# A change to a kernel

A Trainium2 kernel in raw Bass for eight cores. Each change is traced through the code before it is run; then its result is given, and at the end why.

## The inputs

From the reference program:

~~~python
D_MODEL = 1024
BATCH = 1
SEQ = 256
DEPTH = 1
MIX_WIDTH = D_MODEL
FOURIER_WIDTH = D_MODEL // 4
FOURIER_GROUPS = 4
FOURIER_GROUP_DIM = FOURIER_WIDTH // FOURIER_GROUPS
ATTN_WIDTH = MIX_WIDTH - FOURIER_WIDTH
HEAD_DIM = 64
ATTN_HEADS = ATTN_WIDTH // HEAD_DIM
IN_PROJ_WIDTH = FOURIER_WIDTH + 3 * ATTN_WIDTH
DILATED_BRANCHES = ((128, 1), (512, 4), (2048, 16))
Q_BLOCK = 128
ROPE_THETA = 10000.0
NEG_INF = -1e30
PEER_N_KEYS = 128
PEER_N_EXPERTS = PEER_N_KEYS * PEER_N_KEYS
PEER_HEADS = 8
PEER_KEY_DIM = 128
PEER_HALF = PEER_KEY_DIM // 2
PEER_TOPK = 16
TOKEN_CHUNK = 128
LN_EPS = 1e-5
DEEPNORM_ALPHA = (2.0 * DEPTH) ** 0.25
DEEPNORM_BETA = (8.0 * DEPTH) ** -0.25
kernel_name = "hymba_fnet_longnet_peer_encoder"
_drawn_inputs = setup_inputs
def setup_inputs(seed: int = 0) -> dict:
    key = jax.random.key(seed)
    ks = jax.random.split(key, 18)
    d = D_MODEL
    x = _normal(ks[0], (BATCH, SEQ, d), 1.0)
    c = _normal(ks[1], (BATCH, d), 1.0)
    positions = (jnp.arange(SEQ, dtype=jnp.int32)[None, :]
                 + jax.random.randint(ks[2], (BATCH, 1), 0, 1024, dtype=jnp.int32))
    w_ada = _normal(ks[3], (DEPTH, d, 6 * d), 0.2 * d ** -0.5)
    b_ada = _normal(ks[4], (DEPTH, 6 * d), 0.01)
    w_in = _normal(ks[5], (DEPTH, d, IN_PROJ_WIDTH), d ** -0.5)
    b_in = _normal(ks[6], (DEPTH, IN_PROJ_WIDTH), 0.01)
    w_fourier = _normal(ks[7], (DEPTH, FOURIER_GROUPS, FOURIER_GROUP_DIM, FOURIER_GROUP_DIM), FOURIER_GROUP_DIM ** -0.5)
    w_out = _normal(ks[8], (DEPTH, MIX_WIDTH, d), DEEPNORM_BETA * MIX_WIDTH ** -0.5)
    b_out = _normal(ks[9], (DEPTH, d), 0.01)
    ln1_gain = 1.0 + _normal(ks[10], (DEPTH, d), 0.02)
    ln1_bias = _normal(ks[11], (DEPTH, d), 0.02)
    w_peer_q = _normal(ks[12], (DEPTH, d, PEER_HEADS * PEER_KEY_DIM), d ** -0.5)
    peer_subkeys = _normal(ks[13], (DEPTH, PEER_HEADS, 2, PEER_N_KEYS, PEER_HALF), PEER_HALF ** -0.5)
    peer_u = _normal(ks[14], (DEPTH, PEER_N_EXPERTS, d), d ** -0.5)
    peer_v = _normal(ks[15], (DEPTH, PEER_N_EXPERTS, d), DEEPNORM_BETA)
    ln2_gain = 1.0 + _normal(ks[16], (DEPTH, d), 0.02)
    ln2_bias = _normal(ks[17], (DEPTH, d), 0.02)
    return {"x": x, "c": c, "positions": positions,
            "w_ada": w_ada, "b_ada": b_ada, "w_in": w_in, "b_in": b_in,
            "w_fourier": w_fourier, "w_out": w_out, "b_out": b_out,
            "ln1_gain": ln1_gain, "ln1_bias": ln1_bias,
            "w_peer_q": w_peer_q, "peer_subkeys": peer_subkeys,
            "peer_u": peer_u, "peer_v": peer_v,
            "ln2_gain": ln2_gain, "ln2_bias": ln2_bias}
def setup_inputs(seed=0):
    import zlib
    import numpy as np
    out = dict(_drawn_inputs(seed))
    spreads = {}
    factors = {'b_in': 3.024, 'ln2_gain': 2.86, 'ln2_bias': 2.874}
    for name, (base, spread) in spreads.items():
        noise = np.random.default_rng([zlib.crc32(name.encode()), seed]).standard_normal(out[name].shape)
        drawn = base * np.exp(spread * noise) if base else spread * noise
        out[name] = __import__('jax').numpy.asarray(drawn.astype(out[name].dtype))
    for name, factor in factors.items():
        out[name] = (out[name] * factor).astype(out[name].dtype)
    return out
~~~

## The kernel

This version passes the check below. Parts that the changes do not touch are left out, as marked.

~~~python
import math
import numpy as np
import concourse.bass as bass
from concourse import mybir
from contextlib import ExitStack
NCORES = 8
D, S = 1024, 256
KD = D // 128
OWN = S // NCORES
NJ = 128 // OWN
QC = D // NJ
FW, AW, NH, HD = 256, 768, 12, 64
NI = NH // NJ
NEXP, NK, PH, TOPK = 16384, 128, 8, 16
ALPHA = 2.0 ** 0.25
EPS = 1e-5
HEAD = [[2 * j, (8, 10, 9, 11)[j], 2 * j + 1] for j in range(NJ)]
WK, WV, WQ, WF, WEND = 0, AW, 2 * AW, 3 * AW, 3 * AW + FW
T_IDENT, T_MASK, T_SEQ, T_SUM, T_SAME, T_FREQ, T_IOTA, T_GROUP, T_END = (
    0, 128, 384, 512, 576, 704, 736, 752, 756)
R_GAIN1, R_BIAS1, R_GAIN2, R_BIAS2, R_END = (n * QC for n in range(5))
R_GATE1, R_BOUT, R_GATE2, R_SPREAD = (n * QC for n in range(4))
R_OPEN_END = R_SPREAD + 128
M_C, M_SCALE1, M_SHIFT1, M_SCALE2, M_SHIFT2, M_VALUE, M_END = 0, 8, 16, 24, 32, 40, 46
SLOTS = 18
GATHERS = 2 * TOPK
HALF = TOPK // 2
LOW_DVE = 512
def peer_encoder(nc, x, xq, pos, small, rows, open_rows, in_bias, table, chan, ada1, win, wmid, w_fourier, skt,
                 peer_u, peer_v, out):
    f32, f32r, i32, u32 = mybir.dt.float32, mybir.dt.float32r, mybir.dt.int32, mybir.dt.uint32
    ALU, ACT, AX = mybir.AluOpType, mybir.ActivationFunctionType, mybir.AxisListType
    with ExitStack() as ctx:
        base = (nc.sbuf_base + 63) // 64 * 64
        top = [0]
        def at(name, word, n, dt=f32):
            return nc.alloc_sbuf_tensor_at(name, [128, n], dt, offset=base + 4 * word)
        def new(name, n, dt=f32):
            top[0] += (n + 7) // 8 * 8
            return at(name, top[0] - (n + 7) // 8 * 8, n, dt)
        def sem(name):
            return ctx.enter_context(nc.semaphore(name))
        SLOT = [9216 * (n // 2) + 4096 * (n % 2) for n in range(8)]
        top[0] = 36864
        piece = [at(f"slot{n}", SLOT[n], 4096 + 1024 * (n % 2)) for n in range(8)]
        experts = at("experts", SLOT[4], SLOTS * D)
        STAGE = SLOT[7]
        rows4 = at("rows4", STAGE, R_END + NI * HD)
        bias_row = at("bias_row", STAGE + 1216, AW + FW)
        wfd = at("wfd", STAGE + 2240, 256)
        chans = at("chans", STAGE + 2496, 256)
        win_hi = [at(f"win_hi{q}", SLOT[2 * q], 2 * 2 * AW, f32r) for q in range(4)]
        win_lo = [at(f"win_lo{q}", SLOT[2 * q + 1], 2 * WEND, f32r) for q in range(4)]
        R1, R2, R3 = top[0], top[0] + 2048, top[0] + 4096
        top[0] += 6144
        hn = at("hn", R1, 2048)
        keys = at("keys", R1, 2 * AW)
        skT = at("skT", R1, PH * NK)
        hnT = at("hnT", R2, KD * S)
        keyT = at("keyT", R2, 6 * S)
        hT_hi = at("hT_hi", R3, KD * S, f32r)
        hT_lo = at("hT_lo", R2, KD * S, f32r)
        vals = at("vals", R3, 2 * AW)
        h2x = at("h2x", R3, KD * 128)
        prob, probT = new("prob", NI * S), new("probT", NI * S)
        wsel = at("wsel", top[0] - 2 * NI * S, GATHERS * OWN)
        mod2 = at("mod2", top[0] - 2 * NI * S, 2 * QC)
        acc, rope_w = at("acc", top[0] - 2 * NI * S, 512), at("rope_w", top[0] - 2 * NI * S + 512, 192)
        rowq, row_open = new("rowq", R_END), new("row_open", R_OPEN_END)
        xqs, x1, gate1, gate2, tq, hq = (new(n, QC) for n in ("xqs", "x1", "gate1", "gate2", "tq", "hq"))
        ht = at("ht", top[0] - 5 * QC, 2 * 2 * S)
        qr = at("qr", top[0] - 5 * QC, 2 * NI * HD)
        gtn, gt = new("gtn", KD * 64), new("gt", KD * 64)
        subs = at("subs", top[0] - 1024, 512)
        cands = at("cands", top[0] - 512, 512)
        mixT, h2T, qpT = new("mixT", KD * OWN), new("h2T", KD * OWN), new("qpT", 2 * 128)
        wcs = new("wcs", 512)
        qz = new("qz", NH * OWN)
        const = new("const", T_END)
        smalls = new("smalls", M_END)
        ones = new("ones", 128)
        csil, csilr = new("csil", 8), new("csilr", KD * OWN)
        modc, modc2 = new("modc", 16), new("modc2", 16)
        poss, posf = new("poss", 3, i32), new("posf", 3)
        rope_t = new("rope_t", 96)
        rope_cs = new("rope_cs", 192)
        stat, stat4 = new("stat", 16), new("stat4", 6 * NJ)
        eps = new("eps", 2)
        smax, ssum = new("smax", 6), new("ssum", 6)
        zt = new("zt", 128)
        subx = at("subx", R2, 512)
        candx = at("candx", R2 + 512, 256)
        onehot = at("onehot", R2 + 768, 256)
        cand8 = at("cand8", R2 + 1024, 64)
        sv, tv = new("sv", 64), new("tv", 32)
        si, tpos = new("si", 64, u32), new("tpos", 32, u32)
        sif, places = new("sif", 64), new("places", 16, u32)
        key_id, ids = new("key_id", 16), new("ids", 32, i32)
        gate, gsum, dots, act_w = new("gate", 32), new("gsum", 4), new("dots", 32), new("act_w", 32)
        assert base + 4 * top[0] <= 229376, top[0]
        PS = ctx.enter_context(nc.psum_tensor("PS", [128, 4096], f32))
        SCORE, PROBT = (7, 2, 5), (4, 1, 3)
        FLIP = (2, 5, 6, 7)
        SUB = ((0, 6), (1, 7))
        def bank(n, a=0, b=512):
            return PS[:, 512 * n + a:512 * n + b]
        group4 = const[:, T_GROUP:T_GROUP + NJ]
        stat_own, stat_quads = (a.rearrange("p (j b) -> p j b", j=NJ) for a in (stat4[:, :], bank(5, 0, 6 * NJ)))
        ident = const[:, T_IDENT:T_IDENT + 128]
        mask = const[:, T_MASK:T_MASK + S]
        seq = const[:, T_SEQ:T_SEQ + 128].rearrange("p (t n) -> p t n", t=2)
        seq_sum = const[:, T_SUM:T_SUM + 64]
        same_token = const[:, T_SAME:T_SAME + 128]
        sel4 = row_open[0:4, R_SPREAD:R_OPEN_END]
        own = const[:, T_SAME:T_SAME + OWN]
        freq = const[:, T_FREQ:T_FREQ + 32]
        iota16 = const[:, T_IOTA:T_IOTA + 16]
        hn3 = hn[:, :].rearrange("p (t d) -> p t d", t=2)
        hnT3 = hnT[:, :].rearrange("p (k t) -> p k t", k=KD)
        ht4 = ht[:, :].rearrange("p (b k t) -> p b k t", b=2, k=2)
# ... lines 121 to 127 left out
        keys3 = keys[:, :].rearrange("p (t n) -> p t n", t=2)
        keyT3 = keyT[:, :].rearrange("p (n t) -> p n t", n=6)
        vals3 = vals[:, :].rearrange("p (t n) -> p t n", t=2)
        prob3 = prob[:, :].rearrange("p (i k) -> p i k", i=NI)
        probT4 = probT[:, :].rearrange("p (i k q) -> p i k q", i=NI, k=2)
        mixT3 = mixT[:, :].rearrange("p (k t) -> p k t", k=KD)
        h2T4 = h2T[:, :].rearrange("p (b j t) -> p b j t", b=2, j=NJ)
        qz3 = qz[:, :].rearrange("p (i n) -> p i n", i=NI)
        wcs4 = wcs[:, :].rearrange("p (n c m) -> p n c m", n=2, c=2)
        wfd3 = wfd[:, :].rearrange("p (n m) -> p n m", n=2)
        skT3 = skT[:, :].rearrange("p (h k) -> p h k", h=PH)
        rope_cs4 = rope_cs[:, :].rearrange("p (a t f) -> p a t f", a=2, t=3)
        rope_w4 = rope_w[:, :].rearrange("p (a t f) -> p a t f", a=2, t=3)
        subs4 = subs[:, :].rearrange("p (s b k) -> p s b k", s=2, b=2)
        wsel3 = wsel[:, :].rearrange("p (n t) -> p n t", n=GATHERS)
        def row(n):
            return rowq[:, n:n + QC]
        def expert(n):
            return experts[:, n % SLOTS * D:(n % SLOTS + 1) * D]
        def expert_in(eng, n):
            eng.wait_ge(in_expert[n % SLOTS], 16 * (n // SLOTS + 1))
        ADA, WIN = [0, 2, 4, 6], [1, 3, 5, 7]
        OUT, GATE1, SCALE2, SHIFT2, GATE2, PEERQ = 8, 10, 12, 14, 16, 18
        ada3 = [piece[n][:, :].rearrange("p (k n) -> p k n", k=KD) for n in ADA]
        win3 = [piece[n][:, :].rearrange("p (k n) -> p k n", k=2) for n in WIN]
        def mid3(n):
            return piece[n % 8][:, 0:4096].rearrange("p (k n) -> p k n", k=4)
        in_small, in_x, in_table, in_rows, in_open, in_stage = (
            sem("in_small"), [sem("in_x0"), sem("in_x1")], sem("in_table"), sem("in_rows"),
            sem("in_open"), sem("in_stage"))
        in_wf, in_xq, in_sk, in_bias_row = sem("in_wf"), sem("in_xq"), sem("in_sk"), sem("in_bias_row")
        in_piece = [sem(f"in_piece{n}") for n in range(20)]
        in_half = [sem(f"in_half{n}") for n in range(5)]
        in_expert = [sem(f"in_expert{n}") for n in range(SLOTS)]
        stored = sem("stored")
        wf_zero, ones_ok, qz_zero, csil_ok, csilr_ok = (
            sem("wf_zero"), sem("ones_ok"), sem("qz_zero"), sem("csil_ok"), sem("csilr_ok"))
        pe_rows, rows_ok, hn_ok, pe_hnT, hnT_ok = (
            sem("pe_rows"), sem("rows_ok"), sem("hn_ok"), sem("pe_hnT"), sem("hnT_ok"))
        pe_gt, gtn_ok, pe_wcs, wcs_ok = sem("pe_gt"), sem("gtn_ok"), sem("pe_wcs"), sem("wcs_ok")
        whi_ok, wlo_dve, wlo_pool, hth_ok, htl_ok = (
            sem("whi_ok"), sem("wlo_dve"), sem("wlo_pool"), sem("hth_ok"), sem("htl_ok"))
        var_ok, root_ok, ang_ok, sin_ok = sem("var_ok"), sem("root_ok"), sem("ang_ok"), sem("sin_ok")
        acc_ok, pe_mod, mod_ok, hT_dve, hT_act, gt_ok = (
            sem("acc_ok"), sem("pe_mod"), sem("mod_ok"), sem("hT_dve"), sem("hT_act"), sem("gt_ok"))
        pe_q, pe_k, pe_v, pe_win = sem("pe_q"), sem("pe_k"), sem("pe_v"), sem("pe_win")
        rope_q, rope_k, pe_qT, qz_ok, pe_kT, kT_dve, kT_act, v_ok, zt_ok = (
            sem("rope_q"), sem("rope_k"), sem("pe_qT"), sem("qz_ok"), sem("pe_kT"), sem("kT_dve"),
            sem("kT_act"), sem("v_ok"), sem("zt_ok"))
        pe_score, smax_ok, exp_ok, norm_ok, pe_pT, pT_ok = (
            sem("pe_score"), sem("smax_ok"), sem("exp_ok"), sem("norm_ok"), sem("pe_pT"), sem("pT_ok"))
        pe_av, pe_mixa, mixa_ok, mix_ok, pe_z = (
            sem("pe_av"), sem("pe_mixa"), sem("mixa_ok"), sem("mix_ok"), sem("pe_z"))
        pe_gate, pe_mod2, mod2_ok, pe_mod2T, modc2_ok = (
            sem("pe_gate"), sem("pe_mod2"), sem("mod2_ok"), sem("pe_mod2T"), sem("modc2_ok"))
        h2x_ok = sem("h2x_ok")
        ms_ok, pe_stats, hq_ok, pe_hqT, h2T_ok = (
            sem("ms_ok"), sem("pe_stats"), sem("hq_ok"), sem("pe_hqT"), sem("h2T_ok"))
        pe_q2, q2_ok, pe_qpT, qpT_ok, pe_sub, sub_ok, pe_hrep = (
            sem("pe_q2"), sem("q2_ok"), sem("pe_qpT"), sem("qpT_ok"), sem("pe_sub"), sem("sub_ok"), sem("pe_hrep"))
        ids_ok, topv_ok, gexp_ok, dot_ok, gelu_ok, wsel_ok, pe_y = (
            sem("ids_ok"), sem("topv_ok"), sem("gexp_ok"), sem("dot_ok"), sem("gelu_ok"), sem("wsel_ok"), sem("pe_y"))
        final_ok = sem("final_ok")
        dve_chain, topk_chain, pool_chain = sem("dve_chain"), sem("topk_chain"), sem("pool_chain")
        block = ctx.enter_context(nc.Block())
        @block.sync
        def _(sp):
            for t in range(2):
                sp.dma_start(hn3[:, t, :], x[t]).then_inc(in_x[t], 16)
            sp.dma_start(smalls[:, :], small).then_inc(in_small, 16)
            sp.dma_start(poss[:, :], pos).then_inc(in_small, 16)
            sp.dma_start(const[:, :], table).then_inc(in_table, 16)
            for n in (*range(16), PEERQ, PEERQ + 1, GATE2, GATE2 + 1):
                slot = piece[n % 8]
                if n == 7:
                    sp.wait_ge(pe_wcs, 1)
                if n in (8, 10, 12, 14):
                    sp.wait_ge(pe_win, (n - 8) // 2 + 1)
                if n == PEERQ:
                    sp.wait_ge(pe_gate, 1)
                if n == GATE2:
                    sp.wait_ge(pe_z, 1)
                if n in ADA:
                    sp.dma_start(slot[:, :], ada1[n // 2]).then_inc(in_piece[n], 16)
                elif n in WIN:
                    sp.dma_start(slot[:, 0:WEND], win[n // 2, :, 0:WEND]).then_inc(in_half[n // 2], 16)
                    sp.dma_start(slot[:, WEND:], win[n // 2, :, WEND:]).then_inc(in_piece[n], 16)
                elif n == PEERQ + 1:
                    sp.dma_start(slot[:, 0:2048], wmid[n - 8, :, 0:2048]).then_inc(in_half[4], 16)
                    sp.dma_start(slot[:, 2048:4096], wmid[n - 8, :, 2048:4096]).then_inc(in_piece[n], 16)
                else:
                    sp.dma_start(slot[:, 0:4096], wmid[n - 8]).then_inc(in_piece[n], 16)
                if n == PEERQ + 1:
                    sp.wait_ge(pe_kT, 4)
                    sp.dma_start(skT[:, :], skt).then_inc(in_sk, 16)
            sp.wait_ge(final_ok, 1)
            sp.dma_start(out, hq[:, :]).then_inc(stored, 16)
            sp.wait_ge(stored, 16)
        @block.gpsimd
        def _(pool):
            pool.memset(wfd[:, :], 0.0).then_inc(wf_zero, 1)
            pool.memset(qz[:, :], 0.0).then_inc(qz_zero, 1)
            pool.wait_ge(wf_zero, 1)
            for g in range(4):
                h0 = (g % 2) * 64
                pool.dma_start(wfd3[h0:h0 + 64, g // 2, h0:h0 + 64], w_fourier[g]).then_inc(in_wf, 16)
            count = [0]
            def link(ins):
                count[0] += 1
                ins.then_inc(pool_chain, 1)
                pool.wait_ge(pool_chain, count[0])
            pool.wait_ge(in_small, 32)
            pool.wait_ge(in_table, 16)
            link(pool.tensor_copy(posf[:, :], poss[:, :]))
            for t in range(3):
                for a in range(2):
                    last = pool.tensor_scalar(rope_w4[:, a, t, :], freq, posf[:, t:t + 1], None, ALU.mult)
            link(last)
            TURN = 2.0 * math.pi
            C1 = 6.28125
            C2 = float(np.float32(np.round((TURN - C1) * 2 ** 21) / 2 ** 21))
            C3 = float(np.float32(TURN - C1 - C2))
            ROUND = 12582912.0
            for a, lead in ((0, 0.25), (1, 0.0)):
                w, n = rope_w[:, 96 * a:96 * a + 96], rope_cs[:, 96 * a:96 * a + 96]
                link(pool.tensor_scalar(n, w, 1.0 / TURN, lead, ALU.mult, ALU.add))
                link(pool.tensor_scalar(n, n, ROUND, None, ALU.add))
                link(pool.tensor_scalar(n, n, ROUND, None, ALU.subtract))
                for part in (C1, C2, C3):
                    link(pool.tensor_scalar(rope_t[:, :], n, -part, None, ALU.mult))
                    link(pool.tensor_tensor(w, w, rope_t[:, :], ALU.add))
                if a == 0:
                    link(pool.tensor_scalar(w, w, math.pi / 2, None, ALU.add))
                lim = 3.1415925
                link(pool.tensor_scalar(w, w, -lim, lim, ALU.max, ALU.min))
            pool.tensor_copy(posf[:, :], poss[:, :]).then_inc(ang_ok, 1)
            for q in range(4):
                for kk in range(2):
                    pool.wait_ge(whi_ok, 2 * q + kk + 1)
                    c = slice(LOW_DVE, 2 * AW)
                    pool.tensor_tensor(lo3[q][:, kk, c], win3[q][:, kk, c], hi3[q][:, kk, c].bitcast(f32),
                                       ALU.subtract).then_inc(wlo_pool, 1)
            for n in range(2 * GATHERS):
                if n < GATHERS and n % HALF == 0:
                    pool.wait_ge(ids_ok, n // HALF + 1)
                before = n - SLOTS
                if before >= 0:
                    pool.wait_ge(*((dot_ok, before + 1) if before < GATHERS else (pe_y, before - GATHERS + 1)))
                r = n % GATHERS
                pool.indirect_dma_start(expert(n), None, peer_u if n < GATHERS else peer_v,
                                        bass.IndirectOffsetOnAxis(ap=ids[:, r:r + 1], axis=0))\
                    .then_inc(in_expert[n % SLOTS], 16)
        @block.scalar
        def _(act):
            act.dma_start(bias_row[0:1, :], in_bias).then_inc(in_bias_row, 16)
            act.dma_start(rows4[0:4, :], rows).then_inc(in_rows, 16)
            act.dma_start(row_open[0:4, :], open_rows).then_inc(in_open, 16)
            act.dma_start(chans[:, :], chan).then_inc(in_stage, 16)
            act.dma_start(xqs[:, :], xq).then_inc(in_xq, 16)
            act.wait_ge(in_small, 32)
            act.activation(csil[:, :], smalls[:, M_C:M_C + 8], ACT.Silu).then_inc(csil_ok, 1)
            roots = [0]
            def root():
                roots[0] += 1
                act.wait_ge(var_ok, roots[0])
                act.activation(stat[:, 14:15], stat[:, 13:14], ACT.Sqrt, bias=eps[:, 0:1]).then_inc(root_ok, 1)
            root()
            root()
            act.wait_ge(pe_rows, 1)
# ... lines 297 to 303 left out
            def upper_weights(q, kk):
                act.wait_ge(acc_ok, q + 1)
                act.wait_ge(*((in_half[q], 16) if kk == 0 else (in_piece[WIN[q]], 16)))
                act.activation(hi3[q][:, kk, :], win3[q][:, kk, 0:2 * AW], ACT.Copy).then_inc(whi_ok, 1)
# ... lines 308 to 326 left out
            act.wait_ge(pe_qT, 1)
            act.wait_ge(qz_zero, 1)
            act.activation(qz3[0:64, 0, :], bank(7, 0, 128)[0:64, :], ACT.Copy)
            act.activation(qz3[64:128, 1, 64:128], bank(7, 64, 128)[64:128, :], ACT.Copy)
# ... lines 331 to 361 left out
            act.wait_ge(pe_q2, 1)
            act.activation(tq[:, :], bank(2, 0, QC), ACT.Copy).then_inc(q2_ok, 1)
            act.wait_ge(pe_qpT, 1)
            act.activation(qpT[:, :], bank(4, 0, 256), ACT.Copy).then_inc(qpT_ok, 1)
# ... lines 366 to 380 left out
        def _(dve):
            count = {}
            def link(ins, signal=None):
                s = dve_chain if signal is None else signal
                count[id(s)] = count.get(id(s), 0) + 1
                ins.then_inc(s, 1)
                dve.wait_ge(s, count[id(s)])
            roots, means = [0], [0]
            def inverse_root():
                roots[0] += 1
                dve.wait_ge(root_ok, roots[0])
                link(dve.reciprocal(stat[:, 15:16], stat[:, 14:15]))
            def normalise_tile(t):
                for n in range(2):
                    link(dve.bn_stats(stat[:, 6 * n:6 * n + 6], hn3[:, t, 512 * n:512 * n + 512]))
                link(dve.bn_aggr(stat[:, 12:14], stat[:, 0:12].rearrange("p (a b) -> p a b", a=2)), var_ok)
                inverse_root()
                link(dve.tensor_scalar(hn3[:, t, :], hn3[:, t, :], stat[:, 12:13], stat[:, 15:16],
                                       ALU.subtract, ALU.mult), hn_ok)
            def quad_statistics(src):
                link(dve.bn_stats(stat[:, 0:6], src))
                link(dve.tensor_tensor(stat_own, stat[:, 0:6].unsqueeze(1).to_broadcast([128, NJ, 6]),
                                       group4.unsqueeze(2).to_broadcast([128, NJ, 6]), ALU.mult), ms_ok)
                means[0] += 1
                dve.wait_ge(pe_stats, means[0])
                link(dve.bn_aggr(stat[:, 12:14], stat_quads), var_ok)
            def weigh(q):
                dve.wait_ge(in_piece[ADA[q]], 16)
                if q >= 1:
                    dve.wait_ge(pe_mod, q)
                w = ada3[q]
                link(dve.tensor_scalar(acc[:, :], w[:, 0, :], csil[:, 0:1], None, ALU.mult))
                for k in range(1, KD):
                    link(dve.scalar_tensor_tensor(acc[:, :], w[:, k, :], csil[:, k:k + 1], acc[:, :],
                                                  ALU.mult, ALU.add), acc_ok if k == KD - 1 else None)
            def lower_weights(q, kk):
                dve.wait_ge(whi_ok, 2 * q + kk + 1)
                c = slice(0, LOW_DVE)
                dve.tensor_tensor(lo3[q][:, kk, c], win3[q][:, kk, c], hi3[q][:, kk, c].bitcast(f32),
                                  ALU.subtract).then_inc(wlo_dve, 1)
            def rotate(src, dst, tmp, n, t):
                s3, d3 = (a.rearrange("p (n two f) -> p n two f", two=2, f=32) for a in (src, dst))
                t3 = tmp.rearrange("p (n two f) -> p n two f", two=2, f=32)
                cs, sn = (rope_cs4[:, a, t, :].unsqueeze(1).to_broadcast([128, n, 32]) for a in range(2))
                dve.tensor_tensor(t3[:, :, 0, :], s3[:, :, 1, :], sn, ALU.mult)
                dve.tensor_tensor(t3[:, :, 1, :], s3[:, :, 0, :], sn, ALU.mult)
                dve.tensor_tensor(d3[:, :, 0, :], s3[:, :, 0, :], cs, ALU.mult)
                link(dve.tensor_tensor(d3[:, :, 1, :], s3[:, :, 1, :], cs, ALU.mult))
                link(dve.tensor_tensor(d3[:, :, 0, :], d3[:, :, 0, :], t3[:, :, 0, :], ALU.subtract))
                return dve.tensor_tensor(d3[:, :, 1, :], d3[:, :, 1, :], t3[:, :, 1, :], ALU.add)
            dve.memset(eps[:, :], EPS)
            link(dve.memset(ones[:, :], 1.0), ones_ok)
            for t in range(2):
                dve.wait_ge(in_x[t], 16)
                normalise_tile(t)
            dve.wait_ge(csil_ok, 1)
            dve.tensor_copy(csilr3, csil[:, :].unsqueeze(2).to_broadcast([128, KD, OWN])).then_inc(csilr_ok, 1)
            for q in range(4):
                weigh(q)
                dve.wait_ge(pe_mod, q + 1)
                k = 2 * q
                dve.scalar_tensor_tensor(modc[:, k:k + 2], bank(7, 4 * q, 4 * q + 2), 1.0,
                                         smalls[:, M_SCALE1 + k:M_SCALE1 + k + 2], ALU.add, ALU.add)
                link(dve.tensor_tensor(modc[:, 8 + k:10 + k], bank(7, 4 * q + 2, 4 * q + 4),
                                       smalls[:, M_SHIFT1 + k:M_SHIFT1 + k + 2], ALU.add), mod_ok)
                dve.wait_ge(hnT_ok, 4)
                if q >= 2:
# ... lines 448 to 478 left out
                dve.wait_ge(exp_ok, i + 1)
                link(dve.reciprocal(ssum[:, 3 + i:4 + i], ssum[:, i:i + 1]))
                dve.tensor_scalar(prob3[:, i, :], prob3[:, i, :], ssum[:, 3 + i:4 + i], None, ALU.mult)\
                    .then_inc(norm_ok, 1)
            dve.wait_ge(pe_av, 1)
            dve.tensor_tensor(mixT3[:, 2:8, :], bank(0, 0, 192).rearrange("p (k t) -> p k t", k=6),
                              smalls[:, M_VALUE:M_VALUE + 6].unsqueeze(2).to_broadcast([128, 6, OWN]),
                              ALU.add).then_inc(mix_ok, 1)
            dve.wait_ge(rows_ok, 1)
            dve.wait_ge(in_xq, 16)
            dve.wait_ge(pe_gate, 1)
            link(dve.tensor_scalar(gate1[:, :], bank(1, QC, 2 * QC), 1.0, None, ALU.add))
            dve.wait_ge(pe_z, 1)
            link(dve.tensor_tensor(hq[:, :], bank(5, QC, 2 * QC), gate1[:, :], ALU.mult))
            link(dve.scalar_tensor_tensor(x1[:, :], xqs[:, :], ALPHA, hq[:, :], ALU.mult, ALU.add))
            quad_statistics(x1[:, :])
            link(dve.scalar_tensor_tensor(x1[:, :], x1[:, :], stat[:, 12:13], row(R_GAIN1), ALU.subtract, ALU.mult))
            inverse_root()
            link(dve.scalar_tensor_tensor(x1[:, :], x1[:, :], stat[:, 15:16], row(R_BIAS1), ALU.mult, ALU.add))
            quad_statistics(x1[:, :])
            inverse_root()
            link(dve.tensor_scalar(hq[:, :], x1[:, :], stat[:, 12:13], stat[:, 15:16], ALU.subtract, ALU.mult), hq_ok)
            dve.wait_ge(pe_mod2T, 1)
            col = bank(7, 0, 512)[:, 0:512].rearrange("p (m b j t) -> p m b j t", m=2, b=2, j=NJ)
            m2 = modc2[:, :].rearrange("p (m b j) -> p m b j", m=2, b=2)
            sm = smalls[:, M_SCALE2:M_SCALE2 + 16].rearrange("p (m b j) -> p m b j", m=2, b=2)
            dve.scalar_tensor_tensor(m2[:, 0], col[:, 0, :, :, 0], 1.0, sm[:, 0], ALU.add, ALU.add)
            link(dve.tensor_tensor(m2[:, 1], col[:, 1, :, :, 0], sm[:, 1], ALU.add), modc2_ok)
# ... lines 507 to 512 left out
            def signal(ins):
                done[0] += 1
                ins.then_inc(topk_chain, 1)
                return done[0]
            def each(op, lists, after):
                n = []
                for a, one in enumerate(lists):
                    if after:
                        dve.wait_ge(topk_chain, after[a])
                    n.append(signal(op(*one)))
                return n
            def first8(lists):
                n = each(lambda v, x, best, where: dve.max(best[:, 0:8], v), lists, None)
                n = each(lambda v, x, best, where: dve.max_index(where[:, 0:8], best[:, 0:8], v), lists, n)
                dve.wait_ge(topk_chain, n[-1])
            def next8(lists):
                n = each(lambda v, x, best, where: dve.match_replace(x, best[:, 0:8], v, -3.0e38), lists, None)
                n = each(lambda v, x, best, where: dve.max(best[:, 8:16], x), lists, n)
                n = each(lambda v, x, best, where: dve.max_index(where[:, 8:16], best[:, 8:16], x), lists, n)
                dve.wait_ge(topk_chain, n[-1])
            def sums(b, cand, width):
                n0 = 32 * b
                c3 = cand.rearrange("p (a b) -> p a b", a=width)
                link(dve.tensor_tensor(c3, sv[:, n0:n0 + width].unsqueeze(2).to_broadcast([128, width, width]),
                                       sv[:, n0 + 16:n0 + 16 + width].unsqueeze(1).to_broadcast([128, width, width]),
                                       ALU.add))
# ... lines 539 to 576 left out
            def weights(b):
                dve.wait_ge(gelu_ok, b + 1)
                r = slice(16 * b, 16 * b + 16)
                link(dve.tensor_tensor(act_w[:, r], act_w[:, r], gate[:, r], ALU.mult))
                dve.tensor_tensor(wsel3[:, r, :], act_w[:, r].unsqueeze(2).to_broadcast([128, TOPK, OWN]),
                                  own.unsqueeze(1).to_broadcast([128, TOPK, OWN]), ALU.mult).then_inc(wsel_ok, 1)
# ... lines 583 to 592 left out
            link(dve.tensor_scalar(gate2[:, :], bank(3, 0, QC), 1.0, None, ALU.add))
            link(dve.tensor_scalar(x1[:, :], x1[:, :], ALPHA, None, ALU.mult))
            dve.wait_ge(pe_y, GATHERS)
            link(dve.tensor_tensor(hq[:, :], bank(2, 0, QC), gate2[:, :], ALU.mult))
            link(dve.tensor_tensor(x1[:, :], x1[:, :], hq[:, :], ALU.add))
            quad_statistics(x1[:, :])
            link(dve.scalar_tensor_tensor(x1[:, :], x1[:, :], stat[:, 12:13], row(R_GAIN2), ALU.subtract, ALU.mult))
            inverse_root()
            dve.scalar_tensor_tensor(hq[:, :], x1[:, :], stat[:, 15:16], row(R_BIAS2), ALU.mult, ALU.add)\
                .then_inc(final_ok, 1)
        @block.tensor
        def _(pe):
            mm = pe.matmul
            def flip(dst, src):
                return pe.transpose(dst, src, ident)
            def quad(n, a=0, j=0):
                return PS[32 * j:32 * j + 32, 512 * n + a:512 * n + a + QC]
            pe.wait_ge(ones_ok, 1)
            pe.wait_ge(in_bias_row, 16)
            for t in range(2):
                for n in range(0, AW, 512):
                    e = min(n + 512, AW)
                    mm(PS[:, 1536 * t + n:1536 * t + e], ones[0:1, :], bias_row[0:1, n:e], start=True, stop=False,
                       skip_group_check=True)
            pe.wait_ge(in_table, 16)
            pe.wait_ge(in_rows, 16)
            pe.wait_ge(in_open, 16)
            for n in range(0, R_END, 512):
                last = mm(PS[:, 3072 + n:3072 + n + 512], sel4, rows4[0:4, n:n + 512], start=True, stop=True)
            last.then_inc(pe_rows, 1)
            for t in range(2):
                pe.wait_ge(hn_ok, t + 1)
                for k in range(KD):
                    if t == 0 and k == 4:
                        pe.wait_ge(rows_ok, 1)
                    last = flip(bank(FLIP[k // 2], (k % 2) * S + t * 128, (k % 2) * S + t * 128 + 128),
                                hn3[:, t, 128 * k:128 * k + 128])
                    if t == 1 and k % 2 == 1:
                        last.then_inc(pe_hnT, 1)
            pe.wait_ge(hnT_ok, 4)
            mm(bank(6, 0, NI * HD), sel4, rows4[0:4, R_END:R_END + NI * HD], start=True, stop=False,
               skip_group_check=True)
            for n in range(2):
                mm(bank(6, 192 + 64 * n, 256 + 64 * n), bias_row[0:1, AW + 128 * n:AW + 128 * n + 128],
                   const[0:1, T_SUM:T_SUM + 64], start=False, stop=False, skip_group_check=True)
            pe.wait_ge(in_wf, 64)
            pe.wait_ge(in_stage, 16)
            for n in range(2):
                for c in range(2):
                    last = mm(bank(5, 256 * n + 128 * c, 256 * n + 128 * c + 128), chans[:, 128 * c:128 * c + 128],
                              wfd3[:, n, :], start=True, stop=True)
            last.then_inc(pe_wcs, 1)
            def mod_columns(q):
                pe.wait_ge(acc_ok, q + 1)
                for a in range(4):
                    last = mm(bank(7, 4 * q + a, 4 * q + a + 1), acc[:, 128 * a:128 * a + 128], ones[:, 0:1],
                              start=True, stop=True)
                last.then_inc(pe_mod, 1)
            mod_columns(0)
            for k in range(KD):
                for t in range(2):
                    last = mm(bank(2, 64 * k, 64 * k + 64), hn3[:, t, 128 * k:128 * k + 128], seq[:, t, :],
                              start=t == 0, stop=t == 1)
            last.then_inc(pe_gt, 1)
            for q in range(4):
                w, end = win3[q], q == 3
                def tokens(kk, ns):
                    for t in range(2):
                        for n in ns:
                            tok, c = slice(128 * t, 128 * t + 128), slice(512 * n, 512 * n + 512)
                            k = 2 * q + kk
                            products = ((hT_hi3, hi3[q]), (hT_hi3, lo3[q]), (hT_lo3, hi3[q]))
                            for i, (h, weights) in enumerate(products):
                                last = mm(bank(3 * t + n), h[:, k, tok], weights[:, kk, c],
                                          start=n == 2 and k == 0 and i == 0, stop=k == KD - 1 and i == 2,
                                          skip_group_check=True)
                    return last
# ... lines 670 to 720 left out
            def by_cond(k):
                return csilr3[:, k, :]
            def key_pairs(pairs, b, tiles):
                for n in pairs:
                    for t in tiles:
                        last = flip(bank(b, (n % 2) * S + 128 * t, (n % 2) * S + 128 * t + 128),
                                    keys3[:, t, 128 * n:128 * n + 128])
                last.then_inc(pe_kT, 1)
            pe.wait_ge(rope_k, 1)
            key_pairs((0, 1), 0, (0,))
            pe.wait_ge(csilr_ok, 1)
            pe.wait_ge(v_ok, 1)
            quad_product(GATE1, by_cond, 1, QC, None, R_GATE1, chunks=range(4))
# ... lines 734 to 774 left out
            def stats_of_quads(n):
                pe.wait_ge(ms_ok, n)
                mm(stat_quads, same_token, stat_own, start=True, stop=True).then_inc(pe_stats, 1)
# ... lines 778 to 804 left out
            pe.wait_ge(qpT_ok, 1)
            pe.wait_ge(in_sk, 16)
            for b in range(2):
                for s in range(2):
# ... lines 809 to 828 left out
            stats_of_quads(3)
def constant_table(core):
    tab = np.zeros((128, T_END), np.float64)
    p = np.arange(128)
    tab[:, T_IDENT:T_IDENT + 128] = np.eye(128)
    token = (OWN * core + np.arange(S)) % S
    own = OWN * core + p % OWN
    off = token[None, :] - own[:, None]
    n = np.zeros(off.shape)
    for window, dil in ((128, 1), (512, 4), (2048, 16)):
        n += (off % dil == 0) & (np.abs(off) <= window // 2)
    tab[:, T_MASK:T_MASK + S] = np.where(n > 0, np.log(np.maximum(n, 1)), -1e30) * HD ** 0.5
    ang = 2 * np.pi * ((token[:, None] * (OWN * core + np.arange(OWN))[None, :]) % S) / S
    both = np.concatenate([np.cos(ang), -np.sin(ang)], 1) / math.sqrt(S * HD)
    tab[:, T_SEQ:T_SEQ + 128] = both.reshape(2, 128, 64).transpose(1, 0, 2).reshape(128, 128)
    tab[:, T_SUM:T_SUM + 64] = both.sum(0)[None, :]
    same = p[:, None] % OWN == p[None, :] % OWN
    tab[:, T_SAME:T_SAME + 128] = same
    tab[:, T_GROUP:T_GROUP + NJ] = p[:, None] // OWN == np.arange(NJ)[None, :]
    tab[:, T_FREQ:T_FREQ + 32] = (np.float32(10000.0) ** (-np.arange(32, dtype=np.float32) / np.float32(32)))
    tab[:, T_IOTA:T_IOTA + 16] = np.arange(16)
    return tab.astype(np.float32)
def channel_table():
    tab = np.zeros((128, 256), np.float64)
    c = np.arange(64)
    ang = 2 * np.pi * (np.outer(c, c) % 64) / 64
    for k, m in enumerate((np.cos(ang), np.sin(ang))):
        for g in range(2):
            tab[64 * g:64 * g + 64, 128 * k + 64 * g:128 * k + 64 * g + 64] = m
    return tab.astype(np.float32)
def kernel(x, c, positions, w_ada, b_ada, w_in, b_in, w_fourier, w_out, b_out, ln1_gain, ln1_bias, w_peer_q,
# ... lines 860 to 863 left out
        peer_subkeys, peer_u, peer_v, ln2_gain, ln2_bias = (
            np.asarray(a) for a in (x, c, positions, w_ada, b_ada, w_in, b_in, w_fourier, w_out, b_out, ln1_gain,
                                    ln1_bias, w_peer_q, peer_subkeys, peer_u, peer_v, ln2_gain, ln2_bias))
    ada, bada, bin_ = w_ada[0], b_ada[0], b_in[0]
    def columns(v):
        return v.reshape(KD, 128).T
    def pairs(v):
        return v.reshape(NJ, 2, 128).transpose(2, 1, 0).reshape(128, KD)
    small = np.ascontiguousarray(np.concatenate(
        [columns(c[0]), columns(bada[D:2 * D]), columns(bada[0:D]), pairs(bada[4 * D:5 * D]),
         pairs(bada[3 * D:4 * D]), bin_[FW + 2 * AW:].reshape(6, 128).T], 1))
    heads = np.array(HEAD).reshape(-1)
    q_order = FW + (heads[:, None] * HD + np.arange(HD)[None, :]).reshape(-1)
    rows = np.ascontiguousarray(np.concatenate(
        [v.reshape(NJ, QC) for v in (ln1_gain[0], ln1_bias[0], ln2_gain[0], ln2_bias[0])] +
        [bin_[q_order].reshape(NJ, NI * HD)], 1))
    spread = np.float32(np.arange(NJ)[:, None] == np.arange(128)[None, :] // OWN)
    open_rows = np.ascontiguousarray(np.concatenate(
        [v.reshape(NJ, QC) for v in (bada[2 * D:3 * D], b_out[0], bada[5 * D:6 * D])] + [spread], 1))
    in_bias = np.ascontiguousarray(np.concatenate([bin_[FW + AW:FW + 2 * AW], bin_[0:FW]])[None, :])
    order = np.concatenate([np.arange(FW + AW, FW + 3 * AW), q_order, np.arange(FW)])
    win = np.ascontiguousarray(w_in[0][:, order].reshape(4, 2, 128, WEND).transpose(0, 2, 1, 3)).reshape(4, 128, -1)
    first = np.concatenate([ada[:, D:2 * D].reshape(D, 4, QC), ada[:, 0:D].reshape(D, 4, QC)], 2)
    ada1 = np.ascontiguousarray(first.reshape(KD, 128, 4, 2 * QC).transpose(2, 1, 0, 3)).reshape(4, 128, -1)
    mats = [w_out[0], ada[:, 2 * D:3 * D], ada[:, 4 * D:5 * D], ada[:, 3 * D:4 * D], ada[:, 5 * D:6 * D], w_peer_q[0]]
    wmid = np.ascontiguousarray(np.stack(mats).reshape(6, 2, 4, 128, D).transpose(0, 1, 3, 2, 4)).reshape(12, 128, -1)
    skt = np.ascontiguousarray(peer_subkeys[0].transpose(1, 3, 0, 2)).reshape(128, PH * NK)
    shared = {"small": small, "rows": rows, "open_rows": open_rows, "in_bias": in_bias, "chan": channel_table(),
              "ada1": ada1, "win": win, "wmid": wmid, "w_fourier": np.ascontiguousarray(w_fourier[0]), "skt": skt,
              "peer_u": np.ascontiguousarray(peer_u[0]), "peer_v": np.ascontiguousarray(peer_v[0])}
    in_maps = []
    for core in range(NCORES):
        token = (OWN * core + np.arange(S)) % S
        own = slice(OWN * core, OWN * core + OWN)
        xr = np.ascontiguousarray(x[0][token].reshape(2, 128, D))
        xq = np.ascontiguousarray(x[0, own].reshape(OWN, NJ, QC).transpose(1, 0, 2)).reshape(128, QC)
        pos = np.ascontiguousarray(np.concatenate(
            [positions[0][token].reshape(2, 128).T, np.tile(positions[0, own], NJ)[:, None]], 1))
        in_maps.append({"x": xr, "xq": xq, "pos": pos, "table": constant_table(core), **shared})
    nc = bacc.Bacc("TRN2", target_bir_lowering=False, num_devices=NCORES)
    names = ["x", "xq", "pos", "small", "rows", "open_rows", "in_bias", "table", "chan", "ada1", "win", "wmid",
             "w_fourier", "skt", "peer_u", "peer_v"]
    args = [nc.dram_tensor(n, in_maps[0][n].shape, mybir.dt.from_np(in_maps[0][n].dtype), kind="ExternalInput").ap()
            for n in names]
    out = nc.dram_tensor("out", (128, QC), mybir.dt.float32, kind="ExternalOutput").ap()
    peer_encoder(nc, *args, out)
    r = run_bass_kernel_spmd(nc, in_maps, core_ids=list(range(NCORES)))
    parts = [r.results[n]["out"].reshape(NJ, OWN, QC).transpose(1, 0, 2).reshape(OWN, D) for n in range(NCORES)]
    return np.concatenate(parts, 0)[None]
~~~

## The check

Each version is built for the chip and then run in the instruction-level simulator with its race detector on. The run must end, and the outputs must be finite and agree with the reference within bounds. A version can fail by a data race, a semaphore race, a deadlock, NaN or inf, wrong values, a read of memory that it has not written, or a refusal by the build. The simulator fills memory that was never written with NaN and refuses most reads of bytes that still belong to an earlier tile.

## Change 1, to the kernel above

~~~diff
--- before.py
+++ after.py
@@ -22,11 +22,12 @@
 R_GATE1, R_BOUT, R_GATE2, R_SPREAD = (n * QC for n in range(4))
 R_OPEN_END = R_SPREAD + 128
 M_C, M_SCALE1, M_SHIFT1, M_SCALE2, M_SHIFT2, M_VALUE, M_END = 0, 8, 16, 24, 32, 40, 46
+K_TABLE, K_SMALL, K_POS, K_XQ, K_END = 0, T_END + 4, T_END + M_END + 6, T_END + M_END + 14, T_END + M_END + 14 + QC
 SLOTS = 18
 GATHERS = 2 * TOPK
 HALF = TOPK // 2
 LOW_DVE = 512
-def peer_encoder(nc, x, xq, pos, small, rows, open_rows, in_bias, table, chan, ada1, win, wmid, w_fourier, skt,
+def peer_encoder(nc, x, pack, rows, open_rows, in_bias, chan, ada1, win, wmid, skt,
                  peer_u, peer_v, out):
     f32, f32r, i32, u32 = mybir.dt.float32, mybir.dt.float32r, mybir.dt.int32, mybir.dt.uint32
     ALU, ACT, AX = mybir.AluOpType, mybir.ActivationFunctionType, mybir.AxisListType
@@ -47,8 +48,8 @@
         STAGE = SLOT[7]
         rows4 = at("rows4", STAGE, R_END + NI * HD)
         bias_row = at("bias_row", STAGE + 1216, AW + FW)
-        wfd = at("wfd", STAGE + 2240, 256)
-        chans = at("chans", STAGE + 2496, 256)
+        wf_chan = at("wf_chan", STAGE + 2240, 512)
+        wfd, chans = wf_chan[:, 0:256], wf_chan[:, 256:512]
         win_hi = [at(f"win_hi{q}", SLOT[2 * q], 2 * 2 * AW, f32r) for q in range(4)]
         win_lo = [at(f"win_lo{q}", SLOT[2 * q + 1], 2 * WEND, f32r) for q in range(4)]
         R1, R2, R3 = top[0], top[0] + 2048, top[0] + 4096
@@ -67,7 +68,7 @@
         mod2 = at("mod2", top[0] - 2 * NI * S, 2 * QC)
         acc, rope_w = at("acc", top[0] - 2 * NI * S, 512), at("rope_w", top[0] - 2 * NI * S + 512, 192)
         rowq, row_open = new("rowq", R_END), new("row_open", R_OPEN_END)
-        xqs, x1, gate1, gate2, tq, hq = (new(n, QC) for n in ("xqs", "x1", "gate1", "gate2", "tq", "hq"))
+        x1, gate1, gate2, tq, hq = (new(n, QC) for n in ("x1", "gate1", "gate2", "tq", "hq"))
         ht = at("ht", top[0] - 5 * QC, 2 * 2 * S)
         qr = at("qr", top[0] - 5 * QC, 2 * NI * HD)
         gtn, gt = new("gtn", KD * 64), new("gt", KD * 64)
@@ -76,12 +77,13 @@
         mixT, h2T, qpT = new("mixT", KD * OWN), new("h2T", KD * OWN), new("qpT", 2 * 128)
         wcs = new("wcs", 512)
         qz = new("qz", NH * OWN)
-        const = new("const", T_END)
-        smalls = new("smalls", M_END)
+        packed = new("packed", K_END)
+        const, smalls = packed[:, K_TABLE:K_TABLE + T_END], packed[:, K_SMALL:K_SMALL + M_END]
+        poss, xqs = packed[:, K_POS:K_POS + 3].bitcast(i32), packed[:, K_XQ:K_XQ + QC]
         ones = new("ones", 128)
         csil, csilr = new("csil", 8), new("csilr", KD * OWN)
         modc, modc2 = new("modc", 16), new("modc2", 16)
-        poss, posf = new("poss", 3, i32), new("posf", 3)
+        posf = new("posf", 3)
         rope_t = new("rope_t", 96)
         rope_cs = new("rope_cs", 192)
         stat, stat4 = new("stat", 16), new("stat4", 6 * NJ)
@@ -134,7 +136,7 @@
         h2T4 = h2T[:, :].rearrange("p (b j t) -> p b j t", b=2, j=NJ)
         qz3 = qz[:, :].rearrange("p (i n) -> p i n", i=NI)
         wcs4 = wcs[:, :].rearrange("p (n c m) -> p n c m", n=2, c=2)
-        wfd3 = wfd[:, :].rearrange("p (n m) -> p n m", n=2)
+        wfd3 = wfd.rearrange("p (n m) -> p n m", n=2)
         skT3 = skT[:, :].rearrange("p (h k) -> p h k", h=PH)
         rope_cs4 = rope_cs[:, :].rearrange("p (a t f) -> p a t f", a=2, t=3)
         rope_w4 = rope_w[:, :].rearrange("p (a t f) -> p a t f", a=2, t=3)
@@ -152,16 +154,14 @@
         win3 = [piece[n][:, :].rearrange("p (k n) -> p k n", k=2) for n in WIN]
         def mid3(n):
             return piece[n % 8][:, 0:4096].rearrange("p (k n) -> p k n", k=4)
-        in_small, in_x, in_table, in_rows, in_open, in_stage = (
-            sem("in_small"), [sem("in_x0"), sem("in_x1")], sem("in_table"), sem("in_rows"),
-            sem("in_open"), sem("in_stage"))
-        in_wf, in_xq, in_sk, in_bias_row = sem("in_wf"), sem("in_xq"), sem("in_sk"), sem("in_bias_row")
+        in_x, in_pack, in_rows, in_open, in_stage = (
+            sem("in_x"), sem("in_pack"), sem("in_rows"), sem("in_open"), sem("in_stage"))
+        in_sk, in_bias_row = sem("in_sk"), sem("in_bias_row")
         in_piece = [sem(f"in_piece{n}") for n in range(20)]
         in_half = [sem(f"in_half{n}") for n in range(5)]
         in_expert = [sem(f"in_expert{n}") for n in range(SLOTS)]
         stored = sem("stored")
-        wf_zero, ones_ok, qz_zero, csil_ok, csilr_ok = (
-            sem("wf_zero"), sem("ones_ok"), sem("qz_zero"), sem("csil_ok"), sem("csilr_ok"))
+        ones_ok, qz_zero, csil_ok, csilr_ok = sem("ones_ok"), sem("qz_zero"), sem("csil_ok"), sem("csilr_ok")
         pe_rows, rows_ok, hn_ok, pe_hnT, hnT_ok = (
             sem("pe_rows"), sem("rows_ok"), sem("hn_ok"), sem("pe_hnT"), sem("hnT_ok"))
         pe_gt, gtn_ok, pe_wcs, wcs_ok = sem("pe_gt"), sem("gtn_ok"), sem("pe_wcs"), sem("wcs_ok")
@@ -192,11 +192,8 @@
         block = ctx.enter_context(nc.Block())
         @block.sync
         def _(sp):
-            for t in range(2):
-                sp.dma_start(hn3[:, t, :], x[t]).then_inc(in_x[t], 16)
-            sp.dma_start(smalls[:, :], small).then_inc(in_small, 16)
-            sp.dma_start(poss[:, :], pos).then_inc(in_small, 16)
-            sp.dma_start(const[:, :], table).then_inc(in_table, 16)
+            sp.dma_start(hn[:, :], x).then_inc(in_x, 16)
+            sp.dma_start(packed[:, :], pack).then_inc(in_pack, 16)
             for n in (*range(16), PEERQ, PEERQ + 1, GATE2, GATE2 + 1):
                 slot = piece[n % 8]
                 if n == 7:
@@ -225,19 +222,13 @@
             sp.wait_ge(stored, 16)
         @block.gpsimd
         def _(pool):
-            pool.memset(wfd[:, :], 0.0).then_inc(wf_zero, 1)
             pool.memset(qz[:, :], 0.0).then_inc(qz_zero, 1)
-            pool.wait_ge(wf_zero, 1)
-            for g in range(4):
-                h0 = (g % 2) * 64
-                pool.dma_start(wfd3[h0:h0 + 64, g // 2, h0:h0 + 64], w_fourier[g]).then_inc(in_wf, 16)
             count = [0]
             def link(ins):
                 count[0] += 1
                 ins.then_inc(pool_chain, 1)
                 pool.wait_ge(pool_chain, count[0])
-            pool.wait_ge(in_small, 32)
-            pool.wait_ge(in_table, 16)
+            pool.wait_ge(in_pack, 16)
             link(pool.tensor_copy(posf[:, :], poss[:, :]))
             for t in range(3):
                 for a in range(2):
@@ -282,9 +273,8 @@
             act.dma_start(bias_row[0:1, :], in_bias).then_inc(in_bias_row, 16)
             act.dma_start(rows4[0:4, :], rows).then_inc(in_rows, 16)
             act.dma_start(row_open[0:4, :], open_rows).then_inc(in_open, 16)
-            act.dma_start(chans[:, :], chan).then_inc(in_stage, 16)
-            act.dma_start(xqs[:, :], xq).then_inc(in_xq, 16)
-            act.wait_ge(in_small, 32)
+            act.dma_start(wf_chan[:, :], chan).then_inc(in_stage, 16)
+            act.wait_ge(in_pack, 16)
             act.activation(csil[:, :], smalls[:, M_C:M_C + 8], ACT.Silu).then_inc(csil_ok, 1)
             roots = [0]
             def root():
@@ -431,7 +421,7 @@
             dve.memset(eps[:, :], EPS)
             link(dve.memset(ones[:, :], 1.0), ones_ok)
             for t in range(2):
-                dve.wait_ge(in_x[t], 16)
+                dve.wait_ge(in_x, 16)
                 normalise_tile(t)
             dve.wait_ge(csil_ok, 1)
             dve.tensor_copy(csilr3, csil[:, :].unsqueeze(2).to_broadcast([128, KD, OWN])).then_inc(csilr_ok, 1)
@@ -485,7 +475,7 @@
                               smalls[:, M_VALUE:M_VALUE + 6].unsqueeze(2).to_broadcast([128, 6, OWN]),
                               ALU.add).then_inc(mix_ok, 1)
             dve.wait_ge(rows_ok, 1)
-            dve.wait_ge(in_xq, 16)
+            dve.wait_ge(in_pack, 16)
             dve.wait_ge(pe_gate, 1)
             link(dve.tensor_scalar(gate1[:, :], bank(1, QC, 2 * QC), 1.0, None, ALU.add))
             dve.wait_ge(pe_z, 1)
@@ -614,7 +604,7 @@
                     e = min(n + 512, AW)
                     mm(PS[:, 1536 * t + n:1536 * t + e], ones[0:1, :], bias_row[0:1, n:e], start=True, stop=False,
                        skip_group_check=True)
-            pe.wait_ge(in_table, 16)
+            pe.wait_ge(in_pack, 16)
             pe.wait_ge(in_rows, 16)
             pe.wait_ge(in_open, 16)
             for n in range(0, R_END, 512):
@@ -635,7 +625,6 @@
             for n in range(2):
                 mm(bank(6, 192 + 64 * n, 256 + 64 * n), bias_row[0:1, AW + 128 * n:AW + 128 * n + 128],
                    const[0:1, T_SUM:T_SUM + 64], start=False, stop=False, skip_group_check=True)
-            pe.wait_ge(in_wf, 64)
             pe.wait_ge(in_stage, 16)
             for n in range(2):
                 for c in range(2):
@@ -887,22 +876,31 @@
     ada1 = np.ascontiguousarray(first.reshape(KD, 128, 4, 2 * QC).transpose(2, 1, 0, 3)).reshape(4, 128, -1)
     mats = [w_out[0], ada[:, 2 * D:3 * D], ada[:, 4 * D:5 * D], ada[:, 3 * D:4 * D], ada[:, 5 * D:6 * D], w_peer_q[0]]
     wmid = np.ascontiguousarray(np.stack(mats).reshape(6, 2, 4, 128, D).transpose(0, 1, 3, 2, 4)).reshape(12, 128, -1)
+    wf_chan = np.zeros((128, 512), np.float32)
+    for g in range(4):
+        h0 = (g % 2) * 64
+        wf_chan[h0:h0 + 64, 128 * (g // 2) + h0:128 * (g // 2) + h0 + 64] = w_fourier[0, g]
+    wf_chan[:, 256:512] = channel_table()
     skt = np.ascontiguousarray(peer_subkeys[0].transpose(1, 3, 0, 2)).reshape(128, PH * NK)
-    shared = {"small": small, "rows": rows, "open_rows": open_rows, "in_bias": in_bias, "chan": channel_table(),
-              "ada1": ada1, "win": win, "wmid": wmid, "w_fourier": np.ascontiguousarray(w_fourier[0]), "skt": skt,
+    shared = {"rows": rows, "open_rows": open_rows, "in_bias": in_bias, "chan": wf_chan,
+              "ada1": ada1, "win": win, "wmid": wmid, "skt": skt,
               "peer_u": np.ascontiguousarray(peer_u[0]), "peer_v": np.ascontiguousarray(peer_v[0])}
     in_maps = []
     for core in range(NCORES):
         token = (OWN * core + np.arange(S)) % S
         own = slice(OWN * core, OWN * core + OWN)
-        xr = np.ascontiguousarray(x[0][token].reshape(2, 128, D))
+        xr = np.ascontiguousarray(x[0][token].reshape(2, 128, D).transpose(1, 0, 2)).reshape(128, 2 * D)
         xq = np.ascontiguousarray(x[0, own].reshape(OWN, NJ, QC).transpose(1, 0, 2)).reshape(128, QC)
         pos = np.ascontiguousarray(np.concatenate(
             [positions[0][token].reshape(2, 128).T, np.tile(positions[0, own], NJ)[:, None]], 1))
-        in_maps.append({"x": xr, "xq": xq, "pos": pos, "table": constant_table(core), **shared})
+        pack = np.zeros((128, K_END), np.float32)
+        pack[:, K_TABLE:K_TABLE + T_END] = constant_table(core)
+        pack[:, K_SMALL:K_SMALL + M_END] = small
+        pack[:, K_POS:K_POS + 3] = np.ascontiguousarray(pos, np.int32).view(np.float32)
+        pack[:, K_XQ:K_XQ + QC] = xq
+        in_maps.append({"x": xr, "pack": pack, **shared})
     nc = bacc.Bacc("TRN2", target_bir_lowering=False, num_devices=NCORES)
-    names = ["x", "xq", "pos", "small", "rows", "open_rows", "in_bias", "table", "chan", "ada1", "win", "wmid",
-             "w_fourier", "skt", "peer_u", "peer_v"]
+    names = ["x", "pack", "rows", "open_rows", "in_bias", "chan", "ada1", "win", "wmid", "skt", "peer_u", "peer_v"]
     args = [nc.dram_tensor(n, in_maps[0][n].shape, mybir.dt.from_np(in_maps[0][n].dtype), kind="ExternalInput").ap()
             for n in names]
     out = nc.dram_tensor("out", (128, QC), mybir.dt.float32, kind="ExternalOutput").ap()
~~~

### Trace

1. The diff, in its order.
 - Constants: `K_TABLE, K_SMALL, K_POS, K_XQ, K_END` added.
 - Signature: `pack` replaces `xq, pos, small, table`; `w_fourier` is dropped.
 - `wf_chan` (512 words at STAGE + 2240) replaces `wfd` and `chans`, now views.
 - `xqs` leaves the list of QC-wide buffers.
 - `packed` replaces `const`, `smalls`, `poss` and `xqs` as views, `poss` by a bitcast.
 - `wfd3` is taken from the view.
 - Semaphores: `in_x` becomes single and `in_pack` is new; `in_small`, `in_table`, `in_xq`, `in_wf`, `wf_zero` go.
 - SP: one load of `hn`, one of `packed`.
 - Pool: memset and four loads of `wfd` go; it waits on `in_pack`.
 - ACT: one load of `wf_chan`; it waits on `in_pack`.
 - DVE: waits on `in_x` and `in_pack`. PE: `in_pack` replaces `in_table`; the `in_wf` wait goes.
 - Host: builds `wf_chan`, the transposed `xr`, and `pack`.

2. Columns of `packed`. T_END = 756 and M_END = 46. `K_SMALL` = 760, ending at 806. `K_POS` = 756 + 46 + 6 = 808, ending at 811. `K_XQ` = 756 + 46 + 14 = 816, ending at `K_END` = 1072. The four ranges are disjoint: 0..756, 760..806, 808..811, 816..1072. The host fills the same ranges from `np.zeros((128, K_END))`, so the gaps are zeros rather than unwritten bytes.

3. Does the space total move? `new` rounds to 8 words. Formerly `xqs` took 256, `const` 760, `smalls` 48, `poss` 8, together 1072 words. `packed` takes 1072. The total is identical, so the assert on 229376 meets the same number.

4. Do overlays placed by `top[0] -` shift? `ht` and `qr` are at `top[0] - 5 * QC`, formed just after the list. The list was six buffers with `xqs` first, so five back was `x1`. It is now five buffers with `x1` first, so five back is again `x1`. `ht` has 1024 words and covers `x1, gate1, gate2, tq`, exactly as before; `hq` stays outside. `subs` and `cands` sit over `gtn` and `gt`, whose declarations follow unchanged. `xqs`, which must live until the x1 computation, now lies in `packed`, which no printed overlay touches.

5. Is `poss` readable as int32? The host writes `np.ascontiguousarray(pos, np.int32).view(np.float32)`: shape (128, 3), same item size, assigned float32 to float32, so the bits survive. The values are tiny float subnormals, finite. The load is float32 to float32, a copy with no cast. `packed[:, K_POS:K_POS + 3].bitcast(i32)` keeps the 4-byte element and an aligned start, 3232 bytes into the tensor. `pool.tensor_copy(posf[:, :], poss[:, :])` then converts integers to float, as it did with a separate int32 tensor. Nothing computes on those words as floats: `freq` and `smalls` cover other columns.

6. `hn`. The host's `reshape(2, 128, D).transpose(1, 0, 2).reshape(128, 2 * D)` puts token 128t + p at row p, columns 1024t..1024t+1023. `hn3` is `"p (t d) -> p t d"`, so t = 0 reads 0..1023 and t = 1 reads 1024..2047. One load adds 16 to `in_x`; DVE waits for 16 in both trips. Could normalising t = 0 in place collide with the rest of the load? No: the Trainium skill says that the full 16 means all data has landed, and DVE passes only then.

7. `wf_chan`. It occupies STAGE + 2240 to STAGE + 2752, the union of the old 2240..2496 and 2496..2752. For g = 0 the host writes rows 0..63, columns 0..63; g = 1 rows 64..127, columns 64..127; g = 3 rows 64..127, columns 128 + 64 = 192..255. The old target `wfd3[h0:h0 + 64, g // 2, h0:h0 + 64]` names the same places. The rest of the block is host zeros, replacing the memset. Columns 256..511 receive the channel table, which has 256 columns. At this point `w_fourier` is the whole array, so `w_fourier[0, g]` is 64 by 64.

8. Removed waits around `wfd`. The old chain was memset, `wf_zero`, loads, `in_wf` at 64. Memset and partial loads have both become one load with `in_stage`, and PE still has `pe.wait_ge(in_stage, 16)` directly before the four matmuls on `chans` and `wfd3`. Does the later load into slot 7 race with it? SP waits `pe_wcs` ≥ 1 at n == 7. PE reaches that increment only after `in_bias_row`, `in_rows` and `in_stage`, so every writer of the staging area has landed and its matmul reads precede the signal. The Trainium skill states that matmuls complete in program order, so the last one's increment covers the earlier ones.

9. Pool's start. `qz` memset still increments `qz_zero`, which ACT waits before writing `qz3`. `wf_zero` guarded only `wfd`. The first `link` after it starts `pool_chain` at 1 as before. `rope_w` and `posf` have no new writer.

10. Readers of `packed`, each engine in turn. ACT's Silu follows its `in_pack` wait. Pool's `poss` and `freq` follow its own. PE reads `ident`, `seq` and `const[0:1, ...]` after `pe.wait_ge(in_pack, 16)`; the bias matmuls ahead of it read only `ones` and `bias_row`. DVE reads `smalls` for `modc` after `csil_ok`, which ACT increments after `in_pack`, so the load is ordered through ACT. `group4` and `xqs` come after `dve.wait_ge(in_pack, 16)`. The old `in_small` needed 32 for two loads; one load gives 16 and every printed wait asks 16.

11. Could a wait hang? Both SP loads are issued before SP's first wait, so `in_pack` and `in_x` always fill. ACT issues its four loads before waiting. No circular wait is introduced. Each new semaphore has one increment source, so no wait has two possible meanings.

12. Legality and names. `const`, `smalls`, `poss`, `xqs`, `wfd` and `chans` are now access patterns; printed uses slice, rearrange or unsqueeze them, operations already used on access patterns. Each view keeps partitions in dim 0 at 0 and unit column step. The `names` list of twelve matches the new signature order. Unprinted lines could mention a dropped semaphore; nothing printed shows one.

13. Weighing. The riskiest new access is the integer read of `poss` inside a float tensor; the host `.view(np.float32)`, the matching `bitcast(i32)` and `pool.wait_ge(in_pack, 16)` close it. The staging reuse is closed by `pe_wcs`. No fault was found; the forecast is a pass.

Verdict before the run: it passes the check (chance of passing: 91 in 100).

### Result

The version passed the check. It also gave the right result on a Trainium2 chip.

## Why change 1 passed

A near version read memory that it had not written, or went out of bounds:

~~~text
RuntimeError: Attempt to read data for sbuf tensor smalls_106 (id: 63) accessed memory that's potentially conflicting with
  - packed_104 (line 38, 
~~~

From that version to this one:

~~~diff
--- before.py
+++ after.py
@@ -49,7 +49,6 @@
         rows4 = at("rows4", STAGE, R_END + NI * HD)
         bias_row = at("bias_row", STAGE + 1216, AW + FW)
-        wfd = at("wfd", STAGE + 2240, 256)
-        chans = at("chans", STAGE + 2496, 256)
         wf_chan = at("wf_chan", STAGE + 2240, 512)
+        wfd, chans = wf_chan[:, 0:256], wf_chan[:, 256:512]
         win_hi = [at(f"win_hi{q}", SLOT[2 * q], 2 * 2 * AW, f32r) for q in range(4)]
         win_lo = [at(f"win_lo{q}", SLOT[2 * q + 1], 2 * WEND, f32r) for q in range(4)]
@@ -79,8 +78,7 @@
         wcs = new("wcs", 512)
         qz = new("qz", NH * OWN)
-        K0 = top[0]
         packed = new("packed", K_END)
-        const, smalls = at("const", K0 + K_TABLE, T_END), at("smalls", K0 + K_SMALL, M_END)
-        poss, xqs = at("poss", K0 + K_POS, 3, i32), at("xqs", K0 + K_XQ, QC)
+        const, smalls = packed[:, K_TABLE:K_TABLE + T_END], packed[:, K_SMALL:K_SMALL + M_END]
+        poss, xqs = packed[:, K_POS:K_POS + 3].bitcast(i32), packed[:, K_XQ:K_XQ + QC]
         ones = new("ones", 128)
         csil, csilr = new("csil", 8), new("csilr", KD * OWN)
@@ -139,5 +137,5 @@
         qz3 = qz[:, :].rearrange("p (i n) -> p i n", i=NI)
         wcs4 = wcs[:, :].rearrange("p (n c m) -> p n c m", n=2, c=2)
-        wfd3 = wfd[:, :].rearrange("p (n m) -> p n m", n=2)
+        wfd3 = wfd.rearrange("p (n m) -> p n m", n=2)
         skT3 = skT[:, :].rearrange("p (h k) -> p h k", h=PH)
         rope_cs4 = rope_cs[:, :].rearrange("p (a t f) -> p a t f", a=2, t=3)
~~~

The change loads many inputs with one DMA and reads them under other names. The easiest place to break is how those names are made. Here `const`, `smalls`, `poss` and `xqs` are slices of `packed`, for example `smalls` in `const, smalls = packed[:, K_TABLE:K_TABLE + T_END], packed[:, K_SMALL:K_SMALL + M_END]`. The bytes that `sp.dma_start(packed[:, :], pack)` writes are therefore read as the same tensor, after `in_pack` reaches 16.

The near version placed separate tensors over the same bytes: `at("const", K0 + K_TABLE, T_END), at("smalls", K0 + K_SMALL, M_END)`. Its message names that pair: a read of `smalls_106` conflicts with `packed_104`. The reader is likely ACT's Silu on `smalls[:, M_C:M_C + 8]`; the message does not name the instruction. The deciding rule comes from the message and the checker: most reads of bytes that still belong to one tensor are refused when made under another tensor allocated over them.

`wf_chan` with separate `wfd` and `chans` had the same form; whether it would also be refused is not shown, because the message stops at `smalls`. An overlay such as `rows4` in the slot of `piece[7]` is different: `act.dma_start(rows4[0:4, :], rows)` writes it under the name that PE then reads. The near version's addresses equal these; whether it would go wrong on a chip is not shown.

The trace in hindsight. The forecast was right, but the deciding contrast was not stated. Steps 1 and 12 note that the new names are views and access patterns, and step 5 follows the bitcast; none says that tensors laid over `packed` would be refused. Step 13 ranked the integer read of `poss` as riskiest, while the near version failed on `smalls`. Recounted: 256 + 760 + 48 + 8 = 1072 words equals `K_END`, and `ht` still starts at `x1`. Step 10 rested partly on left-out lines, since the uses of `mask` and `iota16` are not printed; step 12 left the dropped semaphore names in unprinted lines open. The passing run settles that doubt about names, and the chip result settles the bitcast of `poss`.

To carry over. When several loads are merged into one buffer, check that each old name is a slice or bitcast of the tensor that the DMA writes, not a second tensor allocated at the same offset, since this simulator refuses most reads of one tensor's bytes through another.
